# A change to a kernel

A Trainium2 kernel in raw Bass. Each change is traced through the code before it is run; then its result is given, and at the end why.

## The inputs

From the reference program:

~~~python
D_MODEL = 1024
BATCH = 1
SEQ = 512
DEPTH = 2
GRID_W = 64
CTX_LEN = 256
EPS = 1e-6
N_MIXERS = 3
POOL_SLOT, ATTN_SLOT, SGU_SLOT = 0, 1, 2
N_POOL_LAYERS = len(range(POOL_SLOT, DEPTH, N_MIXERS))
N_ATTN_LAYERS = len(range(ATTN_SLOT, DEPTH, N_MIXERS))
N_SGU_LAYERS = len(range(SGU_SLOT, DEPTH, N_MIXERS))
CTX_LAST_READER = max([i for i in range(DEPTH) if i % N_MIXERS == ATTN_SLOT], default=-1)
POOL_WINDOWS = (2, 4, 8, 16)
POOL_GROUPS = len(POOL_WINDOWS)
POOL_CH = D_MODEL // POOL_GROUPS
HEAD_DIM = 64
N_Q_HEADS = D_MODEL // HEAD_DIM
N_KV_HEADS = 4
Q_PER_KV = N_Q_HEADS // N_KV_HEADS
Q_DIM = N_Q_HEADS * HEAD_DIM
KV_DIM = N_KV_HEADS * HEAD_DIM
QKV_DIM = Q_DIM + 2 * KV_DIM
ROPE_THETA = 10000.0
ROPE_AXIS_DIM = HEAD_DIM // 2
Q_BLOCK = 128
CHUNK = 128
SGU_WIDTH = D_MODEL
SGU_CH = 128
SGU_GROUPS = SGU_WIDTH // SGU_CH
N_EXPERT_GROUPS = 4
EXPERTS_PER_GROUP = 4
N_EXPERTS = N_EXPERT_GROUPS * EXPERTS_PER_GROUP
TOPK_IN_GROUP = 2
D_EXPERT = 256
def setup_inputs(seed=0):
    out = dict(first_inputs(seed))
    for name, value in second_inputs(seed + 1).items():
        if name != "x":
            out[name + "_2"] = value
    return out
def setup_inputs(seed=0):
    import zlib
    import numpy as np
    out = dict(_drawn_inputs(seed))
    spreads = {}
    factors = {'norm1_g': 4.539,
     'pool_ls': 3.415,
     'attn_qg': 8.0,
     'attn_kg': 8.0,
     'moe_brg': 20.754,
     'moe_bre': 37.401,
     'norm2_g': 6.733,
     'pool_b': 3.188,
     'ffn_conv_b_2': 20.933,
     'norm_gains_2': 4.614}
    for name, (base, spread) in spreads.items():
        noise = np.random.default_rng([zlib.crc32(name.encode()), seed]).standard_normal(out[name].shape)
        drawn = base * np.exp(spread * noise) if base else spread * noise
        out[name] = __import__('jax').numpy.asarray(drawn.astype(out[name].dtype))
    for name, factor in factors.items():
        out[name] = (out[name] * factor).astype(out[name].dtype)
    return out
~~~

## The kernel

This version passes the check below. Parts that the changes do not touch are left out, as marked.

~~~python
import numpy as np
import concourse.bass as bass
from concourse import mybir
F32 = mybir.dt.float32
F32R = mybir.dt.float32r
BF16 = mybir.dt.bfloat16
I32 = mybir.dt.int32
U32 = mybir.dt.uint32
ALU = mybir.AluOpType
ACT = mybir.ActivationFunctionType
AX = mybir.AxisListType
NB0, NB1 = 27, 23
EPS = 1e-6
NEG = -1e30
CELL = 2048
CELLS = 9
# ... lines 17 to 26 left out
NCST = _lay(CST, [("ident", 128), ("mean", 32), ("sel", 512), ("ones", 128), ("blk", 128), ("ntri", 128), ("nones", 128),
                  ("tris", 128), ("flip", 128), ("rot", 128), ("sbm", 128), ("desc", 4), ("iota", 32),
                  ("one16", 16), ("edge", 64), ("eps", 1)])
PHASES=[]
def build(nc, A):
# ... lines 32 to 36 left out
    class Engine:
# ... lines 38 to 40 left out
        def w(self, *marks):
            for m in marks:
                if m is not None and self.seen.get(m.key, 0) < m.val:
                    if self.queue is None:
                        self.eng.wait_ge(m.sem, m.val)
                    else:
                        self.queue.append(lambda m=m: self.eng.wait_ge(m.sem, m.val))
                    self.seen[m.key] = m.val
            return self
        def d(self, ins):
            ins.then_inc(self.sem, 1)
            self.n += 1
            return Mark(self.sem, self.name, self.n)
# ... lines 54 to 59 left out
        def last(self):
            return Mark(self.sem, self.name, self.n)
    class Dma:
        def __init__(self, name):
            self.sem, self.name, self.n = nc.alloc_semaphore("d_" + name), "d_" + name, 0
        def d(self, ins):
            ins.then_inc(self.sem, 16)
            self.n += 16
            return Mark(self.sem, self.name, self.n)
        def next(self):
            self.n += 16
            return Mark(self.sem, self.name, self.n)
# ... lines 72 to 74 left out
    T, V, S, G, Y = nc.tensor, nc.vector, nc.scalar, nc.gpsimd, nc.sync
    def join(*extra):
        marks = [e.last() for e in (pe, dve, act, pool)]
# ... lines 78 to 95 left out
    ring = sb("ring", CELL * CELLS)
# ... lines 97 to 101 left out
    sq = place("sq", [128, 4, 512], F32)
# ... lines 103 to 107 left out
    RS = place("RS", [128, 5, 2, 1024], F32R, where["ring"] + 4 * CELL * 4)
# ... lines 109 to 111 left out
    PS = nc.alloc_psum_tensor("PS", [128, 8, 512], F32)
    def C(name):
        return cst[:, CST[name][0]:CST[name][0] + CST[name][1]]
# ... lines 115 to 128 left out
    def view(base, off, *shape):
        n = 1
        for s in shape:
            n *= s
        v = base[:, off:off + n]
        names = "abcd"[:len(shape)]
        if len(shape) > 1:
            v = v.rearrange("p (%s) -> p %s" % (" ".join(names), " ".join(names)),
                            **{c: s for c, s in zip(names[1:], shape[1:])})
        return v
    cell_read = [[] for _ in range(CELLS)]
    ring_cells = [CELLS]
    cell_sem = [Dma(f"ring{i}") for i in range(CELLS)]
    sp_list = []
    ring_at = [0]
    class Unit:
        def __init__(self, src, n, reg=None):
            k = -(-n // CELL)
# ... lines 147 to 156 left out
            self.ap = ring[:, self.c * CELL:self.c * CELL + n]
            self.m = cell_sem[self.c].next()
            sp_list.append((waits, self.ap, src, self.m, reg))
        def v(self, *shape):
            return view(ring, self.c * CELL, *shape)
        def free(self, *marks):
            for i in range(self.c, self.c + self.k):
                cell_read[i] = list(marks)
    place_read = [None] * 5
    def split(place, src, loaded, products):
        a = src.shape[1]
        hi, lo = [RS[:, place, x, :].rearrange("p (a n) -> p a n", a=a) for x in range(2)]
        m_hi = act.w(loaded, products).d(S.activation(hi, src, ACT.Copy))
        m_lo = dve.w(loaded, products, m_hi).d(V.tensor_tensor(lo, src, hi.bitcast(F32), ALU.subtract))
        return hi, lo, m_hi, m_lo
    class Stream:
        def __init__(self, units, places):
            self.units, self.places = units, places
            self.todo = [(q, f, i == len(v) - 1) for q, (_, _, v) in enumerate(units) for i, f in enumerate(v)]
# ... lines 176 to 179 left out
    def split_ahead(st):
        while len(st.made) < min(len(st.todo), st.i + st.places):
            q, view_of, last = st.todo[len(st.made)]
# ... lines 183 to 185 left out
            hi, lo, m_hi, m_lo = split(place, view_of(st.u[q]), st.u[q].m, place_read[place])
            if last:
# ... lines 188 to 203 left out
    bank = [[] for _ in range(8)]
    def mm3(out, l, r, start, stop):
        mm(out, l[0], r[0], start, False)
        mm(out, l[0], r[1], False, False)
        return mm(out, l[1], r[0], False, stop)
    def mm(out, l, r, start, stop):
        return T.matmul(out, l, r, start=start, stop=stop, skip_group_check=True)
    d_c, d_v, d_x, d_xc = Dma("c"), Dma("v"), Dma("x"), Dma("xc")
# ... lines 212 to 215 left out
    m_sc = act.w(m_v, m_sc).d(S.activation(sc[:, :, 0:2], VC("cc").rearrange("p (k s) -> p k s", s=2), ACT.Silu))
# ... lines 217 to 219 left out
    d_pw = Dma("pw")
    m_pw = d_pw.next()
    def load_x():
        for X, src, q, s in ((XL, "xT", d_x, 0), (XC, "ctxT", d_xc, 1)):
            m = q.next()
            sp_list.append(([], X[:, :, :], A[src].rearrange("(c p) n -> p c n", p=128), m, None))
# ... lines 226 to 228 left out
    ident = C("ident")
# ... lines 230 to 232 left out
    dve.d(V.tensor_scalar(negm[:, :], C("sbm"), -1.0, -NEG, ALU.add, ALU.mult))
    row_use = [None, None]
    row_n = [0]
    def adaln_rows(layer, n, b):
# ... lines 237 to 242 left out
        for k in range(8):
            for j in range(4):
                i = mm(PS[32 * j:32 * j + 32, b, 0:128], sc[:, k, :], w[:, k, j * 128:(j + 1) * 128], k == 0, k == 7)
        m = pe.d(i)
        u.free(m)
        m = act.w(m, row_use[r]).d(S.activation(adrow[:, r, :], PS[:, b, 0:128], ACT.Copy))
        bank[b] = [m]
        return layer, n, r, m
    def adaln_cols(rows, b):
# ... lines 252 to 254 left out
        bias = VC("bmod", layer * 48 + 4 * n, 4).unsqueeze(2).to_broadcast([128, 4, 2])
        bank[b] = [dve.w(m).d(V.tensor_tensor(mod[:, layer, 4 * n:4 * n + 4, :], cols, bias, ALU.add))]
# ... lines 257 to 274 left out
    sq_use, rs_use, sq_n = [None] * 4, [None, None], [0]
    def sums_begin(s):
        act.d(S.activation(tiny[:, s:s + 1], C("eps"), ACT.Sqrt))
    squared = {}
    def square(s, c, x, ready, on_dve=False):
        i = sq_n[0] % 4
        sq_n[0] += 1
        q = sq[:, i, 0:x.shape[-1]]
        if on_dve:
            m = dve.w(sq_use[i], *ready).d(V.tensor_tensor(q, x, x, ALU.mult))
        else:
            m = act.w(sq_use[i], *ready).d(S.activation(q, x, ACT.Square))
        squared[(s, c)] = i, m
    def sums_add(s, c, n):
        i, m = squared[(s, c)]
        pe.w(m, *(bank[s] if c == 0 else []))
        for j in range(n // 128):
            x = mm(PS[32 * j:32 * j + 32, s, 0:128], C("mean"), sq[:, i, j * 128:(j + 1) * 128], c == 0, c == 7)
        sq_use[i] = pe.d(x)
        return sq_use[i]
    def sums_end(s, n, m):
        G = n // 128
        r = rs[0:32 * G, s, :]
        m = act.w(m, rs_use[s]).d(S.activation(r, PS[0:32 * G, s, 0:128], ACT.Sqrt, bias=C("eps")[0:32 * G, :]))
        bank[s] = [m]
        m = dve.w(m).d(V.reciprocal(r, r))
        pe.w(m, *bank[2 + s])
        for j in range(G):
            x = mm(PS[:, 2 + s, j * 128:(j + 1) * 128], C("sel")[0:32 * G, j * 128:(j + 1) * 128], r, True, True)
        rs_use[s] = pe.d(x)
        return PS[:, 2 + s, 0:n], rs_use[s]
    def rstd(src, n, s, ready, both=False):
        phase('rstd')
        sums_begin(s)
        for c in range(8):
            square(s, c, src(c), ready[c], both and c % 2 == 1)
# ... lines 311 to 315 left out
    def modulated(layer, k, out, streams, rs_=None):
# ... lines 317 to 319 left out
        dve.w(pe.last(), act.last(), dve.last())
        for s in streams:
# ... lines 322 to 324 left out
            for c in range(8):
# ... lines 326 to 329 left out
                marks[s].append(act.w(m1).d(S.activation(o, o, ACT.Identity,
                                                         bias=mod[:, layer, 24 * k + c, s:s + 1])))
# ... lines 332 to 335 left out
    def pool_mixer(rs_, filler):
        phase('pool_mixer')
        PH = HB[:, :].rearrange("p (c n) -> p c n", n=800)
# ... lines 339 to 346 left out
        def windows(g):
            h = 1 << g
            src = PH[:, 2 * g:2 * g + 2, :]
            x = src
# ... lines 351 to 353 left out
            for st in range(g + 1):
                d = 1 << st
                dst = (Sa, Sb)[st % 2]
                m = dve.w(m).d(V.tensor_tensor(dst[:, :, 0:n - d], src[:, :, 0:n - d], src[:, :, d:n], ALU.add))
                n -= d
                src = dst
            dve.w(m)
            for s, (a, o, L) in enumerate(((8, 0, 512), (536, 512, 256))):
                m = dve.d(V.scalar_tensor_tensor(
                    out=PT[:, 2 * g:2 * g + 2, o:o + L], in0=src[:, :, a - h:a - h + L], scalar=0.5 / h,
                    in1=x[:, :, a:a + L], op0=ALU.mult, op1=ALU.subtract))
                E = C("edge")[:, g * 16:g * 16 + 16]
                for at, t, k in ((0, 0, h), (8, L - h + 1, h - 1)):
# ... lines 367 to 369 left out
                    m1 = dve.d(V.tensor_tensor(tmp, src[:, :, a - h + t:a - h + t + k],
# ... lines 371 to 376 left out
        for g in range(4):
            m = ahead[g]
            pe.w(m, m_pw)
            for mo in range(2):
                c = 2 * g + mo
                for s, (o, L, X) in enumerate(((0, 512, XL), (512, 256, XC))):
                    b = 2 + (2 * c + s) % 4
                    pe.w(*bank[b])
                    for k in range(2):
                        i = mm(PS[:, b, 0:L], w[:, g, k, mo * 128:(mo + 1) * 128], PT[:, 2 * g + k, o:o + L],
# ... lines 387 to 389 left out
                    ma = act.w(mp, prev[c % 2]).d(S.activation(y, PS[:, b, 0:L], ACT.Identity,
                                                        scale=plv[:, 0, c, s:s + 1], bias=plv[:, 1, c, s:s + 1]))
                    bank[b] = [ma]
                    mx = pool.w(ma).d(G.tensor_tensor(X[:, c, :], X[:, c, :], y, ALU.add))
# ... lines 394 to 399 left out
    d_xs0 = Dma("xs0")
    d_sc = [Dma(f"sc{i}") for i in range(12)]
    d_xs = [Dma(f"xs_{i}") for i in range(3)]
    d_ys = [Dma(f"ys_{i}") for i in range(2)]
    d_ga = [Dma(f"ga{i}") for i in range(8)]
# ... lines 405 to 408 left out
    def clear_slots(after):
# ... lines 410 to 412 left out
        zero_mark.append(d_xs0.d(S.dma_start(XS.rearrange("(b p) n -> p b n", p=128),
                                             z.unsqueeze(1).to_broadcast([128, NB0, 1024]))))
    def moe(layer, nt, NB, filler, rs_=None):
# ... lines 416 to 424 left out
        for o, n, b in segs:
            x, groups = b - 4, n // 128
            pe.w(*bank[b])
            for k in range(8):
                pe.w(mh[x][k])
                for q in range(groups):
                    i = mm(PS[32 * q:32 * q + 32, b, 0:128], wr[:, k, :], H[:, k, o + q * 128:o + q * 128 + 128],
# ... lines 432 to 436 left out
        for t in range(nt):
# ... lines 438 to 443 left out
            for hf in range(2):
# ... lines 445 to 449 left out
                mt.append(act.w(m).d(S.activation(htok[:, t, hf * 512:(hf + 1) * 512], PS[:, b, :], ACT.Copy)))
# ... lines 451 to 464 left out
        bank[6] = [chain[0]]
# ... lines 466 to 469 left out
        def first_max(x, val, onehot):
            step(V.tensor_reduce(val, x, AX.X, ALU.max))
            step(V.tensor_tensor(onehot, x, bc(val, 2, (nt, 4)), ALU.is_equal))
            step(V.tensor_tensor(onehot, onehot, bc(C("desc"), 1, (nt, 4)), ALU.mult))
# ... lines 474 to 481 left out
        m_gs = act.w(chain[0]).d(S.activation(gs, gs, ACT.Exp))
# ... lines 483 to 488 left out
        step(V.scalar_tensor_tensor(out=e2, in0=O1, scalar=-3e38, in1=ein, op0=ALU.mult, op1=ALU.add))
# ... lines 490 to 492 left out
        m_ex = act.w(chain[0]).d(S.activation(dd, dd, ACT.Exp))
# ... lines 494 to 503 left out
        mm(PS[:, 4, 0:nt * 16], C("tris"), M.rearrange("p t e -> p (t e)"), True, False)
        mm(PS[:, 4, 0:nt * 16], C("ones"), Mc[:, 0:nt, :].rearrange("p t e -> p (t e)"), False, True)
        m_rk = pe.d(mm(PS[:, 5, 0:16], C("ones"), Mc[:, nt, :], True, True))
# ... lines 507 to 519 left out
        step(V.tensor_tensor_scan(end, C("one16"), nbf, 0.0, ALU.mult, ALU.add))
# ... lines 521 to 525 left out
        bank[4] = bank[5] = [chain[0]]
        for i, Si in enumerate((S1, S2)):
# ... lines 528 to 532 left out
        step(V.tensor_tensor(cmpb, bc(end, 1, (NB, 16)), C("iota")[:, 0:NB].unsqueeze(2).to_broadcast([128, NB, 16]),
# ... lines 534 to 542 left out
        for t in range(nt):
            for i in range(2):
                dd_ = d_sc[2 * t + i]
                sc_marks.append(dd_.d(G.indirect_dma_start(
                    XS[:, :], bass.IndirectOffsetOnAxis(slot[:, i, t:t + 1].bitcast(U32), 0), htok[:, t, :], None)))
# ... lines 548 to 554 left out
        sg = [sq[:, i, 0:256] for i in range(2)]
        hd = [sq[:, i, 256:512] for i in range(2)]
# ... lines 557 to 567 left out
        def q_mm(out, l, r, start, stop):
            return lambda: mm(out, l, r, start, stop)
        def q_tr(out, x):
            return lambda: T.transpose(out, x, ident)
        def q_act(out, x, f=ACT.Copy):
            return lambda: S.activation(out, x, f)
        def q_cp(out, x):
            return lambda: V.tensor_copy(out, x)
        def turn(b):
            mks = []
            for hf in range(2):
# ... lines 579 to 585 left out
                dst = xT[b % 2][:, hf * 4:hf * 4 + 4, :].rearrange("p a n -> p (a n)")
                if hf == 0:
                    mk = act.w(m, xT_use.get(b - 2)).qd(q_act(dst, PS[:, k, :]))
                else:
                    mk = dve.w(m, xT_use.get(b - 2)).qd(q_cp(dst, PS[:, k, :]))
# ... lines 591 to 612 left out
        def down(b):
# ... lines 614 to 617 left out
            for hf in range(2):
# ... lines 619 to 623 left out
                dst = yb[b % 2][:, s]
                if hf:
                    mk = dve.w(m, y_use.get(b - 2)).qd(q_cp(dst, PS[:, k, :]))
                else:
                    mk = act.w(m, y_use.get(b - 2)).qd(q_act(dst, PS[:, k, :]))
# ... lines 629 to 635 left out
            act.q(lambda: S.dma_start(XS[b * 128:(b + 1) * 128, :], yb[b % 2]).then_inc(stored.sem, 16))
# ... lines 637 to 649 left out
        def emit(e):
            always = max(i for i, p in enumerate(parts[e]) if p[0] < sure)
# ... lines 652 to 663 left out
            with e.eng.If(r > b):
                for x in queue:
                    x()
            with e.eng.Else():
                skip(e, n0, n1, [stored])
        def tail(e, r, todo):
            if not todo:
                return
            with e.eng.If(r > min(p[0] for p in todo)):
                for p in todo[:12]:
                    step_if(e, r, *p)
                tail(e, r, todo[12:])
            with e.eng.Else():
                skip(e, todo[0][2], todo[-1][3], [p[4] for p in todo])
        def skip(e, n0, n1, stored):
            if n1 > n0:
                e.eng.wait_ge(e.sem, n0)
                e.eng.sem_inc(e.sem, n1 - n0)
            for m in stored:
                if m is not None:
                    e.eng.wait_ge(m.sem, m.val - 16)
                    e.eng.sem_inc(m.sem, 16)
        sure = nt * 2
        load_expert(0)
        load_rows(0)
        load_rows(1)
        load_expert(1)
        part(turn, 0)
        for b in range(NB):
            if b:
                part(turn_hidden, b - 1)
            part(up, b)
            if b + 1 < NB:
                part(turn, b + 1)
            if b:
                part(down, b - 1)
            if b + 2 < NB:
                load_rows(b + 2)
                load_expert(b + 2)
        part(turn_hidden, NB - 1)
        part(down, NB - 1)
        for e in parts:
            emit(e)
        join(y_use[NB - 1], y_use[NB - 2])
        phase('combine')
        ytok = W(0, 6, 1024)
        if layer == 0:
            tables_load()
            tables()
        gb = [W(6144 + i * 1024, 1024) for i in range(8)]
        use = [None] * 4
        issued = []
        tm = []
        for t in range(nt):
            gm = []
            pool.w(use[t % 4])
            for i in range(2):
                n = 2 * (t % 4) + i
                gm.append(d_ga[n].d(G.indirect_dma_start(
                    gb[n], None, XS[:, :], bass.IndirectOffsetOnAxis(slot[:, i, t:t + 1].bitcast(U32), 0))))
            n = 2 * (t % 4)
            m = dve.w(gm[0]).d(V.tensor_scalar(ytok[:, t, :], gb[n], gate[:, 0, t:t + 1], None, ALU.mult))
            use[t % 4] = dve.w(gm[1], m).d(V.scalar_tensor_tensor(
                out=ytok[:, t, :], in0=gb[n + 1], scalar=gate[:, 1, t:t + 1], in1=ytok[:, t, :],
                op0=ALU.mult, op1=ALU.add))
            tm.append(use[t % 4])
            xs_done.extend(gm)
            issued.append(gm[1])
        sp_list.append((issued, None, None, None, None))
        for c in range(8):
            for s in streams:
                X, ts_ = ((XL, range(4)), (XC, range(4, 6)))[s]
                b = (c % 2) * 2 + s
                pe.w(*bank[b], *[tm[t] for t in ts_])
                for i, t in enumerate(ts_):
                    q = T.transpose(PS[:, b, i * 128:(i + 1) * 128], ytok[:, t, c * 128:(c + 1) * 128], ident)
                m = pe.d(q)
                n = len(ts_) * 128
                bank[b] = [dve.w(m).d(V.scalar_tensor_tensor(
                    out=X[:, c, :], in0=PS[:, b, 0:n], scalar=mod[:, layer, 40 + c, s:s + 1], in1=X[:, c, :],
# ... lines 744 to 750 stand in the diff
        st = W(o + 3072 + 1536, 2, 2, 3)
        p_use, t_use, pm, tmk = {}, {}, {}, {}
        rot = [0]
        sm = {}
        def score(u, h):
            sm[(u, h)] = scores(*units_[u], h)
        def most(u, h):
            p, t = units_[u]
            m = sm[(u, h)]
            s3 = PS[:, 2 * h:2 * h + 2, :].rearrange("p a n -> p (a n)")[:, 0:768]
            x = st[:, u % 2, h, :]
            P = Pb[u % 2][h]
            used = p_use.get((u - 2, h))
            if bias is not None:
                b1, b2 = bias(p, t, h)
# ... lines 766 to 771 stand in the diff
            s3, m1, used = sm[(u, h)]
            x = st[:, u % 2, h, :]
            pm[(u, h)] = act.w(m1, used).d(S.activation(Pb[u % 2][h], s3, ACT.Exp, bias=x[:, 0:1], accum_out=x[:, 1:2]))
            if bias is None:
                bank[2 * h] = bank[2 * h + 1] = [pm[(u, h)]]
        def scale(u, h):
            x = st[:, u % 2, h, :]
            m3 = dve.w(pm[(u, h)]).d(V.reciprocal(x[:, 2:3], x[:, 1:2]))
            pm[(u, h)] = dve.w(m3).d(V.tensor_scalar(Pb[u % 2][h], Pb[u % 2][h], x[:, 2:3], None,
                                                                  ALU.mult))
        def turn(u, h):
            mk = []
            for i in range(2):
                b = (4, 5, 7)[rot[0] % 3]
                rot[0] += 1
                pe.w(pm[(u, h)], *bank[b])
                for j in range(3):
                    q = T.transpose(PS[:, b, j * 128:(j + 1) * 128],
                                    Pb[u % 2][h][:, (3 * i + j) * 128:(3 * i + j + 1) * 128], ident)
                m = pe.d(q)
                dst = Tb[h][:, 3 * i:3 * i + 3, :].rearrange("p a n -> p (a n)")
                if i == 0 or bias is not None:
                    k = act.w(m, t_use.get(u - 1)).d(S.activation(dst, PS[:, b, 0:384], ACT.Copy))
                else:
                    k = dve.w(m, t_use.get(u - 1)).d(V.tensor_copy(dst, PS[:, b, 0:384]))
                bank[b] = [k]
                mk.append(k)
            p_use[(u, h)] = m
            tmk[(u, h)] = mk
        def pv(u):
            p, t = units_[u]
            if t == 0:
                pe.w(*bank[6])
            pe.w(*tmk[(u, 0)], *tmk[(u, 1)])
            for n in range(6):
                for h in range(2):
                    i = mm(PS[64 * h:64 * h + 64, 6, t * 128:(t + 1) * 128], values(p, t, n, h), Tb[h][:, n, :],
                           n == 0, n == 5)
            t_use[u] = pe.d(i)
            if t == 3:
                bank[6] = finish(p, t_use[u])
        N = len(units_)
        if before is not None:
            before(0, 4)
        for h in range(2):
            score(0, h)
        for h in range(2):
            most(0, h)
            powers(0, h)
            scale(0, h)
        for u in range(N):
            if u + 1 < N:
                if before is not None:
                    before(u + 1, (4, 5, 7)[rot[0] % 3])
                score(u + 1, 0)
                if bias is None:
                    most(u + 1, 0)
                    powers(u + 1, 0)
            if u:
                pv(u - 1)
            turn(u, 0)
            if u + 1 < N:
                if bias is None:
                    scale(u + 1, 0)
                else:
                    most(u + 1, 0)
                    powers(u + 1, 0)
                score(u + 1, 1)
                if bias is None:
                    most(u + 1, 1)
            turn(u, 1)
            if u + 1 < N:
                if bias is not None:
                    most(u + 1, 1)
                powers(u + 1, 1)
                if bias is not None:
                    scale(u + 1, 0)
                scale(u + 1, 1)
        pv(N - 1)
    d_rope = Dma("rope")
    def attention():
        phase('attention')
        dve.w(*tab_mark)
# ... lines 855 to 859 left out
        m_rope = d_rope.d(S.dma_start(rope, A["rope"]))
        o = 9728
        sq = [W(o + i * 512, 512) for i in range(2)]
# ... lines 863 to 869 left out
        def product(j, it):
            u, w0, src, n, g, rotate, outs, ready = it
# ... lines 872 to 874 left out
            for k in range(8):
                pe.w(ready[k])
                x = mm(PS[:, b, 0:n], w[:, k, w0:w0 + 128], src(k), k == 0, k == 7)
            m = pe.d(x)
            used[u] = m
            hold[j] = act.w(m, hold.get(("sq", j - 2))).d(S.activation(sq[i][:, 0:n], PS[:, b, 0:n], ACT.Square))
        def norm(j, it):
            u, w0, src, n, g, rotate, outs, ready = it
            b, i = (0, 1, 6)[j % 3], j % 2
            pe.w(hold[j], *bank[2 + i])
            m = hold[("sq", j)] = pe.d(mm(PS[:, 2 + i, 0:n], C("blk"), sq[i][:, 0:n], True, True))
            m = act.w(m, hold.get(("rr", j - 2))).d(S.activation(rr[i][:, 0:n], PS[:, 2 + i, 0:n], ACT.Sqrt, bias=C("eps")))
# ... lines 887 to 897 left out
        def turned(j, it):
            u, w0, src, n, g, rotate, outs, ready = it
# ... lines 900 to 904 left out
            m6 = pe.d(mm(PS[:, 4 + i, :], C("rot"), kn[i], True, True))
# ... lines 906 to 917 left out
        for s, (a, n) in enumerate(((0, 512), (512, 256))):
# ... lines 919 to 925 left out
        def v_rows(t):
            b = 7
            pe.w(u.m, *bank[b])
            for k in range(8):
                pe.w(mh[t // 4][k])
                i = mm(PS[:, b, 0:256], HT[:, k, t * 128:(t + 1) * 128], w[:, k, 256:512], k == 0, k == 7)
            m = pe.d(i)
            used[u] = m
            bank[b] = [act.w(m).d(S.activation(Vt[:, t, :], PS[:, b, 0:256], ACT.Copy))]
# ... lines 935 to 949 left out
        def scores(p, t, h):
# ... lines 951 to 953 left out
            mm(PS[:, 2 * h, :], q, K[:, kv, 0:512], True, True)
            return pe.d(mm(PS[:, 2 * h + 1, 0:256], q, K[:, kv, 512:768], True, True))
        def values(p, t, n, h):
            kv = 2 * (p // 4) + h
            return Vt[:, n, kv * 64:kv * 64 + 64]
        out, om = [None], {}
        def finish(p, m):
            om[p] = two_parts(*hs(p), PS[:, 6, :], m)
            return om[p]
        rows = [None]
        def before(u, b):
# ... lines 965 to 973 left out
        place_read[:] = [pe.last()] * 5
        softmax_units([(p, t) for p in range(8) for t in range(4)], scores, None, values, 9728, finish, before)
        sums_begin(0)
        for c in range(8):
# ... lines 978 to 980 left out
            for k in range(8):
                pe.w(*om[k])
                i = mm3(PS[:, b, :], (hi[:, k, :], lo[:, k, :]), hs(k), k == 0, k == 7)
            m = place_read[place] = pe.d(i)
# ... lines 985 to 995 left out
    def normed(i, n, permuted):
        phase('normed')
        R, m = stats(0)
        ready = [m, pe.last(), act.last(), dve.last()]
        ts = [None] * 8
        def rest(c):
            hm[c] = [act.w(ts[c], *ready).d(S.activation(HS[:, c, 0, :], sq[:, c % 4, :], ACT.Copy))]
            e, E = ((pool, G), (dve, V))[c % 2]
            hm[c].append(e.w(*hm[c], ts[c], *ready).d(E.tensor_tensor(HS[:, c, 1, :], sq[:, c % 4, :],
                                                                      HS[:, c, 0, :].bitcast(F32), ALU.subtract)))
            sq_use[c % 4] = hm[c][1]
        for c in range(8):
            x, r, o = XL[:, c, :], R, sq[:, c % 4, :]
# ... lines 1009 to 1011 left out
            dve.w(*ready, sq_use[c % 4])
# ... lines 1013 to 1017 left out
        bank[2] = [ts[7]]
    def hs(k, cols=slice(0, 512)):
        return HS[:, k, 0, cols], HS[:, k, 1, cols]
    def project(st, b):
# ... lines 1022 to 1026 left out
        m = place_read[place] = pe.d(i)
        return m
    def project_rows(st, dst, b0):
        for q in range(4):
# ... lines 1031 to 1040 left out
            m = place_read[place] = pe.d(i)
        for t in range(4):
            bank[b0 + t] = [act.w(m).d(S.activation(dst(t), PS[:, b0 + t, :], ACT.Copy))]
    def project_out(st, kc, src, om):
# ... lines 1045 to 1047 left out
        for c in range(8):
# ... lines 1049 to 1053 left out
            for k in range(kc):
                pe.w(*om[k])
                i = mm3(PS[:, b, :], (hi[:, k, s], lo[:, k, s]), src(k), k == 0, k == kc - 1)
            m = pe.d(i)
            if c % per == per - 1:
                place_read[place] = m
            hm[c] = bank[b] = [act.w(m).d(S.activation(HL[:, c, :], PS[:, b, :], ACT.Copy))]
# ... lines 1061 to 1065 left out
    def add_normed(i, n, permuted, m=None):
# ... lines 1067 to 1071 left out
        for c in range(8):
# ... lines 1073 to 1083 left out
            e, E = ((pool, G), (dve, V))[c % 2]
            xm[0][c] = [e.w(m1, m).d(E.tensor_tensor(x, x, y, ALU.add))]
            an_use[c % 4] = xm[0][c][0]
        bank[2] = [m1]
    def two_parts(hi, lo, src, *ready):
        m = act.w(*ready).d(S.activation(hi, src, ACT.Copy))
        return [m, dve.w(m).d(V.tensor_tensor(lo, src, hi.bitcast(F32), ALU.subtract))]
# ... lines 1091 to 1094 left out
    def stick(st, follow):
# ... lines 1096 to 1099 left out
        q2 = [sq[:, i, :] for i in range(2)]
# ... lines 1101 to 1104 left out
        for i, name in enumerate(("ntri", "nones")):
            m_tr = dve.d(V.tensor_copy(TR[:, i, :], C(name)))
# ... lines 1107 to 1111 left out
        mV = act.last()
        z = [PS[:, 3 * h:3 * h + 3, :].rearrange("p a n -> p (a n)")[:, 0:1280] for h in range(2)]
        qk_m, qk_use, a_m, e_m, tz_use, sp_use, om = {}, {}, {}, {}, {}, {}, {}
        def qk(j):
            i2 = j % 2
            m = project(st, 6)
            mq = act.w(m, qk_use.get(j - 2), *sq_use).d(S.activation(q2[i2], PS[:, 6, :], ACT.Copy, scale=0.125))
# ... lines 1119 to 1126 left out
        def heads(j):
            i2 = j % 2
            pe.w(*qk_m[j])
            for h in range(2):
# ... lines 1131 to 1133 left out
                mm(PS[:, b0, :].rearrange("p (a n) -> p a n", n=128), identb[:, :],
                   negm[:, :].unsqueeze(1).to_broadcast([128, 4, 128]), True, False)
                for n in (1, 2, 3, 0):
                    s, at = slice(n * 128, n * 128 + 128), (n - 1) % 4 * 128
                    mm(PS[:, b0, at:at + 128], k[:, s], q[:, s], False, False)
                mm(PS[:, b0 + 1, 0:128], k[:, 0:128], q[:, 384:512], True, False)
                mm(PS[:, b0 + 1, 128:384], k[:, 0:128], q[:, 128:384], False, False)
                mm(PS[:, b0 + 1, 384:512], k[:, 256:384], q[:, 384:512], False, False)
                mm(PS[:, b0 + 2, 0:128], k[:, 128:256], q[:, 384:512], True, False)
                a_m[h] = pe.d(mm(PS[:, b0 + 2, 128:256], k[:, 128:256], q[:, 256:384], False, False))
            qk_use[j] = a_m[1]
        def powers(j):
            for h in range(2):
                s_ = Sp[h][:, 128:1408]
                if h == 0:
                    m1 = act.w(a_m[h], sp_use.get(h)).d(S.activation(s_, z[h], ACT.Abs))
                else:
                    m1 = dve.w(a_m[h], sp_use.get(h)).d(V.tensor_scalar(
                        s_.bitcast(I32), z[h].bitcast(I32), 0x7fffffff, None, ALU.bitwise_and))
                e_m[h] = act.w(m1).d(S.activation(s_, s_, ACT.Exp, scale=-1.0))
        def softplus(j):
            ms = [None, None]
            for h in range(2):
                s_ = Sp[h]
                m1 = act.w(e_m[h]).d(S.activation(s_[:, 128:1408], s_[:, 128:1408], ACT.Ln, bias=1.0))
                m2 = dve.w(m1, a_m[h]).d(V.scalar_tensor_tensor(
                    out=s_[:, 128:1408], in0=z[h], scalar=0.0, in1=s_[:, 128:1408], op0=ALU.max, op1=ALU.add))
                ms[h] = dve.w(m2).d(V.tensor_tensor(s_[:, 0:128], s_[:, 384:512], s_[:, 1024:1152], ALU.add))
            for h in range(2):
                hi, lo = parts[h]
                m1 = act.w(ms[h], tz_use.get(h)).d(S.activation(hi, Sp[h], ACT.Copy))
                m2 = dve.w(m1).d(V.tensor_tensor(lo, Sp[h], hi.bitcast(F32), ALU.subtract))
                a_m[h] = (m1, m2)
        def sums(j, h):
            b0 = 3 * h
            pe.w(*a_m[h], m_tr)
            nt_, no = TR[:, 0, :], TR[:, 1, :]
            for x in parts[h]:
                mm(PS[:, b0, :], nt_, x[:, 128:640], False, False)
                mm(PS[:, b0 + 1, :], nt_, x[:, 640:1152], False, False)
                mm(PS[:, b0 + 1, :], no, x[:, 0:512], False, False)
                mm(PS[:, b0 + 1, :].rearrange("p (a n) -> p a n", n=256)[:, :, 0:128], no,
                   x[:, 1152:1408].rearrange("p (a n) -> p a n", n=128), False, False)
                mm(PS[:, b0 + 2, 0:256], nt_, x[:, 1152:1408], False, False)
                m = mm(PS[:, b0 + 2, 0:256].rearrange("p (a n) -> p a n", n=128), no,
                       x[:, 0:512].rearrange("p (a n) -> p a n", n=256)[:, :, 0:128], False, False)
            m = pe.d(m)
            sp_use[h] = m
            m1 = act.w(m).d(S.activation(Tz[h], z[h], ACT.Exp))
            for b in range(b0, b0 + 3):
                bank[b] = [m1]
            a_m[h] = (m1,)
        def pv(j, p_m):
            pe.w(mV, *p_m[0], *p_m[1], *bank[7])
            o = [PS[64 * h:64 * h + 64, 7, :] for h in range(2)]
            def v(n, h):
                return Vt[:, n, (2 * j + h) * 64:(2 * j + h) * 64 + 64]
            for n in range(4):
                for h in range(2):
                    at = (n - 1) % 4 * 128
                    mm(o[h][:, n * 128:n * 128 + 128], v(n, h), Tz[h][:, at:at + 128], n == 0, False)
            for n, a, c, L in ((0, 512, 384, 128), (0, 640, 128, 256), (1, 1024, 384, 128), (1, 1152, 256, 128),
                               (2, 896, 384, 128)):
                for h in range(2):
                    i = mm(o[h][:, c:c + L], v(n, h), Tz[h][:, a:a + L], False, n == 2)
            m = pe.d(i)
            tz_use[0] = tz_use[1] = m
        def output(j):
            m = tz_use[0]
            bank[7] = om[j] = two_parts(OR[:, j, :], OL[:, j, :], PS[:, 7, :], m, place_read[3], place_read[4])
        qk(0)
        heads(0)
        powers(0)
        softplus(0)
        qk(1)
        for j in range(8):
            sums(j, 0)
            sums(j, 1)
            p_m = [a_m[0], a_m[1]]
            if j + 1 < 8:
                heads(j + 1)
            pv(j, p_m)
            if j + 1 < 8:
                powers(j + 1)
            output(j)
            if j + 1 < 8:
                softplus(j + 1)
            if j + 2 < 8:
                qk(j + 2)
        for i in range(2):
            sq_use[i] = qk_use[7]
        m_sums = project_out(st, 8, lambda k: (OR[:, k, :], OL[:, k, :]), om)
        place_read[3] = place_read[4] = pe.last()
# ... lines 1227 to 1233 stand in the diff
    def tables_load():
        d_tab.d(S.dma_start(oh[0:33, :], A["onehot"]))
        oh_mark.append(d_tab.d(S.dma_start(rel[0:33, :], A["rel"])))
    def tables():
        pe.w(*oh_mark)
        for i, (g, at, L) in enumerate(((0, 0, 512), (0, 512, 512), (0, 1024, 512), (0, 1536, 256), (1, 1792, 256),
                                        (2, 2048, 256))):
            b = i % 3
            pe.w(*bank[b])
            m = pe.d(mm(PS[0:8, b, 0:L], rel[0:33, g * 8:g * 8 + 8], oh[0:33, at:at + L], True, True))
            bank[b] = [act.w(m).d(S.activation(tb[0:8, at:at + L], PS[0:8, b, 0:L], ACT.Copy))]
        act.w(*bank[b])
        m_tab = d_tab.d(S.dma_start(TAB[:, :], tb[0:8, :]))
        tab_mark.append(m_tab)
    def dilated_stream():
# ... lines 1249 to 1287 stand in the diff
            j = u // 4
            for g in range(3):
                for qk in range(2):
# ... lines 1291 to 1297 stand in the diff
                            pr = slice(64 * h, 64 * h + 64)
# ... lines 1299 to 1306 stand in the diff
            s = slice(t * 128, (t + 1) * 128)
            mm(PS[:, 2 * h, :], q3[:, 0, s], k3[:, 0, h, :], True, True)
            mm(PS[:, 2 * h + 1, 0:128], q3[:, 1, s], k3[:, 1, h, s], True, False)
# ... lines 1310 to 1327 stand in the diff
        m_sums = project_out(st, 4, lambda k: (OT[0][:, k, :], OT[1][:, k, :]), om)
        place_read[3] = place_read[4] = pe.last()
        st = follow()
        add_normed(1, 1, True, m_sums)
        return st
    def ffn_stream(i):
        return begin([(A["ffnu"][i, n], 4096, columns(8, 512)) for n in range(11)] +
                      [(A["ffnd"][i][:, k * 1024:min(k + 4, 22) * 1024], min(4, 22 - k) * 1024,
                         rows(min(4, 22 - k), 1024)) for k in range(0, 22, 4)], 5)
    def ffn(i, st, follow):
        phase('ffn')
        normed(i, 2, False)
        F = W(0, 22, 512)
        fm, f_use = {}, {}
        gu = [[W(11264 + (2 * k + s) * 512, 512) for s in range(2)] for k in range(2)]
        use = {}
        for n in range(11):
            for jj in range(2):
                j = 2 * n + jj
                ms = []
                for s in range(2):
                    b = (2 * j + s) % 4
                    ch = 22 * s + j
                    y = gu[j % 2][s]
                    mp = project(st, b)
                    def cw(tap):
                        return VC("convw", (i * 3 + tap) * 44 + ch, 1)
                    m = act.w(mp, use.get(j - 2)).d(S.activation(y, PS[:, b, :], ACT.Identity, scale=cw(2),
                                                                 bias=VC("convb", i * 44 + ch, 1)))
                    for tap in (1, 0):
                        d = 2 - tap
                        m = dve.w(m, mp).d(V.scalar_tensor_tensor(
                            out=y[:, d:512], in0=PS[:, b, 0:512 - d], scalar=cw(tap), in1=y[:, d:512],
                            op0=ALU.mult, op1=ALU.add))
                    bank[b] = [m]
                    ms.append(m)
                g, uu = gu[j % 2]
                m = act.w(ms[0]).d(S.activation(g, g, ACT.Silu))
                fm[j] = use[j] = dve.w(m, ms[1]).d(V.tensor_tensor(F[:, j, :], g, uu, ALU.mult))
        up = pe.last()
        f2 = {}
        def split_f(k):
            if k < 22:
                f2[k] = two_parts(HS[:, k % 8, 0, :], HS[:, k % 8, 1, :], F[:, k, :], fm[k], up, f_use.get(k - 8))
        for k in range(4):
            split_f(k)
        for k in range(22):
            split_f(k + 4)
            place, hi, lo, m_split = take(st)
            pe.w(m_split, *f2[k])
            for c in range(8):
                if k == 0:
                    pe.w(*bank[c])
                s = slice(c * 128, c * 128 + 128)
                q = mm3(PS[:, c, :], (hi[:, 0, s], lo[:, 0, s]), hs(k % 8), k == 0, k == 21)
                if k == 21:
                    hm[c] = [pe.d(q)]
            m = f_use[k] = place_read[place] = pe.d(q) if k < 21 else hm[7][0]
        for c in range(8):
            if c % 2:
                hm[c] = bank[c] = [dve.w(m, *hm[c]).d(V.tensor_copy(HL[:, c, :], PS[:, c, :]))]
            else:
                hm[c] = bank[c] = [act.w(m, *hm[c]).d(S.activation(HL[:, c, :], PS[:, c, :], ACT.Copy))]
        st = follow()
        add_normed(i, 3, False)
        return st
    adaln_step(0, 0, 6)
    load_x()
    rs_ = {s: stats(s, True) for s in range(2)}
    for n in range(1, 4):
        m_mod = adaln_step(0, n, 6 + n % 2)
    affine(0, 0, m_mod)
    def meanwhile(g):
        for n in range(2 * g + 6, min(2 * g + 8, 12)):
            m_mod = adaln_step(0, n, 6 + n % 2)
        if g == -1:
            pool_gates(m_mod)
        if g == 1:
            affine(0, 1, m_mod)
            clear_slots([])
# ... lines 1408 to 1416 left out
    place_read[:] = [pe.last()] * 5
# ... lines 1418 to 1421 left out
    d_out = Dma("out")
    for q in range(2):
        act.w(*[m for c in range(4 * q, 4 * q + 4) for m in xm[0][c]])
        m = d_out.d(S.dma_start(A["out"].rearrange("(c p) n -> p c n", p=128)[:, 4 * q:4 * q + 4, :],
# ... lines 1426 to 1428 left out
    for waits, dst, src, mark, reg in sp_list:
        if reg is None:
            sp.w(*waits)
            if mark is not None:
                Y.dma_start(dst, src).then_inc(mark.sem, 16)
# ... lines 1434 to 1436 left out
        def load():
            sp.w(*waits)
            x = src
            if table is not None:
                r = Y.value_load(table[0:1, b:b + 1], min_val=0, max_val=31)
                x = src[bass.ds(r, 1), :, :].rearrange("a p n -> (a p) n")
            Y.dma_start(dst, x).then_inc(mark.sem, 16)
# ... lines 1444 to 1460 left out
def _constants():
# ... lines 1462 to 1475 left out
    put("flip", p[:, None] == 127 - p[None, :])
# ... lines 1477 to 1524 left out
def kernel(**inputs):
# ... lines 1526 to 1579 left out
    A = {k: nc.dram_tensor("in_" + k, list(v.shape), F32, kind="ExternalInput").ap() for k, v in arrays.items()}
    A["out"] = nc.dram_tensor("out_x", [1024, 512], F32, kind="ExternalOutput").ap()
    A["xs"] = nc.dram_tensor("xs", [NB0 * 128, 1024], F32, kind="Internal").ap()
    A["tab"] = nc.dram_tensor("tab", [8, 2304], F32, kind="Internal").ap()
# ... lines 1584 to 1586 left out
~~~

## The check

Each version is built for the chip and then run in the instruction-level simulator with its race detector on. The run must end, and the outputs must be finite and agree with the reference within bounds. A version can fail by a data race, a semaphore race, a deadlock, NaN or inf, wrong values, a read of memory that it has not written, or a refusal by the build. The simulator fills memory that was never written with NaN and refuses most reads of bytes that still belong to an earlier tile.

## Change 1, to the kernel above

~~~diff
--- before.py
+++ after.py
@@ -744,7 +744,7 @@
                     op0=ALU.mult, op1=ALU.add))]
                 xm[s][c] = bank[b]
     xs_done, tab_mark = [], []
-    def softmax_units(units_, scores, bias, values, o, finish, before=None):
+    def softmax_units(units_, scores, bias, values, o, finish, before=None, biased=None):
         phase('softmax_units')
         Pb = [[W(o + (2 * i + h) * 768, 768) for h in range(2)] for i in range(2)]
         Tb = [W(o + 3072 + h * 768, 6, 128) for h in range(2)]
@@ -766,6 +766,7 @@
                 dve.w(m, used).d(V.tensor_tensor(P[:, 0:512], s3[:, 0:512], b1, ALU.add))
                 m = dve.d(V.tensor_tensor(P[:, 512:768], s3[:, 512:768], b2, ALU.add))
                 bank[2 * h] = bank[2 * h + 1] = [m]
+                biased(p, t, h, m)
                 s3 = P
             sm[(u, h)] = s3, dve.w(m).d(V.tensor_reduce(x[:, 0:1], s3, AX.X, ALU.max, negate=True)), used
         def powers(u, h):
@@ -1227,7 +1228,7 @@
         st = follow()
         add_normed(0, 1, False, m_sums)
         return st
-    d_tab, d_raw = Dma("tab"), Dma("raw")
+    d_tab, d_raw = Dma("tab"), [Dma(f"raw{i}") for i in range(3)]
     TAB = A["tab"]
     oh, tb, rel = HB[:, 0:2304], HB[:, 2304:4608], HB[:, 4608:4632]
     oh_mark = []
@@ -1249,39 +1250,28 @@
         return begin([(A["dilv"][n], 4096, rows(8, 512)) for n in range(3)] +
                       [(A["dilqk"][n], 4096, columns(8, 512)) for n in range(6)] +
                       [(A["dilo"], 4096, columns(4, 1024))], 2)
+    def blocks(x):
+        return x.rearrange("p (t n) -> p t n", n=128)
     def dilated(st, follow):
         phase('dilated')
         normed(1, 0, True)
         Vt = W(0, 3, 4, 512)
         q3 = W(6144, 3, 512)
         k3 = W(7680, 3, 2, 512)
-        raw = view(sq[:, :, :].rearrange("p a n -> p (a n)"), 0, 9, 128)
-        ZB = view(sq[:, :, :].rearrange("p a n -> p (a n)"), 1152, 2, 2, 128)
-        ZA = view(ring, 6 * CELL, 2, 7, 128)
+        ZT = [view(sq[:, :, :].rearrange("p a n -> p (a n)"), 0, 9, 128)] + [
+            view(ring, 6 * CELL + 1152 * i, 9, 128) for i in range(2)]
         o = 10752
         OT = [RS[:, 3 + i, :, :].rearrange("p b n -> p (b n)").rearrange("p (a n) -> p a n", n=512) for i in range(2)]
         mz = dve.d(V.memset(k3, 0.0))
         for g in range(3):
             project_rows(st, lambda t: Vt[:, g, t, :], 4 * ((g + 1) % 2))
-        raw_use = [list(sq_use)]
-        k_use, z_use, om = [None], [[place_read[2]]], {}
-        raw_m = [None]
+        k_use, om = [None], {}
+        z_use = [list(sq_use), [place_read[2]], [place_read[2]]]
         zm = {}
-        def fetch(j, h):
-            src = bass.AP(TAB.tensor, (2 * j + h) * 2304, [[1, 128], [256, 9], [1, 128]])
-            pool.w(tab_mark[0], *raw_use[0])
-            raw_m[0] = d_raw.d(G.dma_start(raw, src))
-        def flip(j, h):
-            for i, (s0, ns, dst) in enumerate(((0, 4, ZA[:, h, 0:4, :]), (4, 3, ZA[:, h, 4:7, :]), (7, 2, ZB[:, h, :, :]))):
-                pe.w(raw_m[0], *bank[i % 3])
-                m = pe.d(mm(PS[:, i % 3, 0:ns * 128], C("flip"), raw[:, s0:s0 + ns, :].rearrange("p s l -> p (s l)"),
-                            True, True))
-                mf = dve.w(m, *z_use[0]).d(V.tensor_copy(dst.rearrange("p s l -> p (s l)"), PS[:, i % 3, 0:ns * 128]))
-                bank[i % 3] = [mf]
-            zm[h] = mf
-            raw_use[0] = [m]
-            if (j, h) != (3, 1):
-                fetch(j + h, 1 - h)
+        def fetch(i):
+            src = bass.AP(TAB.tensor, i * 2304, [[1, 128], [256, 9], [1, 128]])
+            pool.w(tab_mark[0], *z_use[i % 3])
+            zm[i] = d_raw[i % 3].d(G.dma_start(ZT[i % 3], src))
         def before(u, b):
             if u % 4:
                 return
@@ -1291,7 +1281,8 @@
                     b = 4 + qk
                     m = project(st, b)
                     if qk == 0:
-                        bank[b] = [act.w(m, k_use[0]).d(S.activation(q3[:, g, :], PS[:, b, :], ACT.Copy, scale=0.125))]
+                        bank[b] = [act.w(m, k_use[0]).d(S.activation(
+                            blocks(q3[:, g, :]), blocks(PS[:, b, :])[:, :, ::-1], ACT.Copy, scale=0.125))]
                         kq[0] = bank[b]
                     else:
                         for h in range(2):
@@ -1299,8 +1290,6 @@
                             mk = dve.w(m, mz, k_use[0]).d(V.tensor_copy(k3[pr, g, h, :], PS[pr, b, :]))
                         bank[b] = [mk]
                         kq[0] = kq[0] + [mk]
-                if g:
-                    flip(j, g - 1)
         kq = [None]
         def scores(p, t, h):
             pe.w(*bank[2 * h], *bank[2 * h + 1], *kq[0])
@@ -1310,18 +1299,25 @@
             k_use[0] = pe.d(mm(PS[:, 2 * h + 1, 128:256], q3[:, 2, s], k3[:, 2, h, s], False, True))
             return k_use[0]
         def bias(p, t, h):
-            dve.w(zm[h])
-            return (ZA[:, h, 3 - t:7 - t, :].rearrange("p s l -> p (s l)"),
-                    ZB[:, h, :, :].rearrange("p s l -> p (s l)"))
+            i = 2 * p + h
+            dve.w(zm[i])
+            z = ZT[i % 3]
+            return z[:, 3 - t:7 - t, :].rearrange("p s l -> p (s l)"), z[:, 7:9, :].rearrange("p s l -> p (s l)")
+        def biased(p, t, h, m):
+            i = 2 * p + h
+            if t == 3 and i + 3 < 8:
+                z_use[i % 3] = [m]
+                fetch(i + 3)
         def values(p, t, n, h):
             g, c = ((0, n) if n < 4 else (n - 3, t))
             return Vt[:, g, c, (2 * p + h) * 64:(2 * p + h) * 64 + 64]
         def finish(p, m):
-            om[p] = two_parts(OT[0][:, p, :], OT[1][:, p, :], PS[:, 6, :], m, place_read[3], place_read[4])
-            z_use[0] = [dve.last()]
+            om[p] = two_parts(blocks(OT[0][:, p, :]), blocks(OT[1][:, p, :]), blocks(PS[:, 6, :])[:, :, ::-1], m,
+                              place_read[3], place_read[4])
             return om[p]
-        fetch(0, 0)
-        softmax_units([(j, t) for j in range(4) for t in range(4)], scores, bias, values, o, finish, before)
+        for i in range(3):
+            fetch(i)
+        softmax_units([(j, t) for j in range(4) for t in range(4)], scores, bias, values, o, finish, before, biased)
         place_read[2] = dve.last()
         for i in range(4):
             sq_use[i] = dve.last()
~~~

### Trace

1. The hunks in order.
 - `softmax_units` takes a new argument `biased`.
 - `most` calls `biased(p, t, h, m)` after the two bias adds.
 - `d_raw` becomes three semaphores.
 - `blocks` is a new helper, a `[p, t, 128]` view.
 - `raw`, `ZA`, `ZB` give way to `ZT`, three images of 9×128 floats: one in `sq`, two in `ring` from `6 * CELL`.
 - `flip`, with its matmuls and copies in banks 0 to 2, goes. `fetch(i)` sends the table straight into `ZT[i % 3]`.
 - The q copy reads PSUM with each 128 block reversed.
 - `before` no longer calls `flip`.
 - `bias` reads `ZT`, and `biased` refetches at t = 3.
 - `finish` reverses each block back and no longer sets `z_use`.
 - Three fetches precede the softmax.

2. `biased` argument. The attention call passes `None` as bias, so the `if bias is not None` branch is not entered there and the default `None` is never called. The dilated call passes the function. This hunk holds.

3. Semaphores. Image i uses `d_raw[i % 3]`: 0,3,6 on the first, 1,4,7 on the second, 2,5 on the third. Is a second DMA on one semaphore ever in flight with the first? `fetch(i + 3)` waits on the DVE mark of the add at t = 3. DVE reached that add after `dve.w(zm[i])`, so the earlier DMA had given its full 16. The Trainium skill's DMA page warns about two DMAs in flight sharing a semaphore; here there is only one per semaphore.

4. Reversal. Before, `C("flip")` gave partition p the table row 127 − p. Now the raw row stays at p, and `blocks(PS[:, b, :])[:, :, ::-1]` puts query 127 − p of the block at column p of q3. All three g go through this same line, so `q3[:, 0, s]`, `q3[:, 1, s]` and `q3[:, 2, s]` name the same query order. Score row p is therefore query 127 − p with table row p, which is the old pairing. Bank 6 columns come out reversed per block and `finish` reads them reversed. `two_parts` gives both instructions 3-D shapes `[128, 4, 128]`, and `hi.bitcast(F32)` has the same shape. Both engines may read PSUM in fp32, and the step of −1 stays inside dim 2, not the partition dim. The arithmetic agrees.

5. Table read bounds. The largest offset in row i is 127 + 8·256 + 127 = 2302, below 2304. The row index 0 to 7 fits `TAB` of 8 rows. No overrun.

6. `ZT[0]` in `sq`: floats 0 to 1151 of 2048. `z_use[0] = list(sq_use)` covers the last readers left by `normed`. All later readers are DVE adds, and at the end every `sq_use[i]` becomes `dve.last()`. Closed.

7. `ZT[1]` and `ZT[2]` in `ring`. Offsets in floats: `6 * CELL` = 12288. `ZT[1]` is 12288 to 13439. `ZT[2]` is 13440 to 14591. `RS` starts at cell 4 (float 8192), and each place is 2×1024 = 2048 floats. Place 2 is 12288 to 14335 and place 3 is 14336 to 16383. The old `ZA` took 2·7·128 = 1792 floats, ending at 14079, inside place 2. The two new images need 2304 floats, 256 more than place 2 holds. So `ZT[2]` floats 896 to 1151, exactly slabs 7 and 8, lie on place 3 floats 0 to 255.

8. Who owns place 3? `OT = [RS[:, 3 + i, ...]]` viewed as (a n) with n = 512, so the shared bytes are `OT[0][:, 0, 0:256]`: the high part of pair 0 for the first 256 columns. `finish(0, ...)` writes them.

9. When does that happen against the reads of `ZT[2]`? Image 2 is p = 1, h = 0, units 4 to 7, and it is fetched before the softmax.
 - Loop u = 3: `most(4, 0)` reads slabs 7:9 of `ZT[2]`, still right.
 - Loop u = 4: `pv(3)` has t = 3 and calls `finish(0)`. ACT writes `OT[0][:, 0, :]`, replacing slabs 7 and 8. Then `most(5, 0)` adds those bytes as b2.
 - Loops u = 5 and 6: `most(6, 0)` and `most(7, 0)` do the same.
 Three of four units of pair 1, head 0 get attention outputs in place of the bias on score columns 512 to 767.

10. Is this a race rather than wrong data? For the read in `most(4, 0)`: `powers(4, 0)` makes ACT wait on the `tensor_reduce` mark, later on DVE than the adds, and it comes before `finish(0)` on ACT. So read before write is ordered. For `most(5, 0)`: DVE in `two_parts` waits for the ACT hi mark before the subtract, and the read follows that wait. Ordered too, with the wrong contents.

11. Second damage, the other way. In loop u = 6, `most(7, 0)` has t = 3, i = 2, so `biased` calls `fetch(5)` into `ZT[2]`. That DMA overwrites `OT[0][:, 0, 0:256]`, final since loop 4, with table values. Pool waits on a DVE mark that lies after the ACT write and the lo subtract, so this is ordered. No later code rewrites pair 0: `finish(1)`, `(2)`, `(3)` start at place offsets 512, 1024, 1536. `bias(2, 0, 1)` waits on `zm[5]`, and the later PE work depends on that DVE result, so `project_out` reads the DMA data in order. It multiplies table values as the high part of pair 0, with `OT[1]` holding the old low part.

12. Of the `place_read` marks, the initial `fetch(2)`, which reaches into place 3, waits for `place_read[2]` only. Could it meet an older reader of place 3? The printed `place_read[:] = [pe.last()] * 5` sets all places alike, but its surroundings are left out. The dilated stream has 2 places, so neither place 2 nor 3 is used by its splits. Nothing printed shows an unordered reader.

13. Removed waits: the `flip` waits on banks 0 to 2 go with their writes. `scores` still waits on `bank[2 * h]`, `bank[2 * h + 1]` and `kq`, and `k_use` still guards q3 and k3. No access is left bare.

14. Weighing. Synchronisation, shapes and reversal hold on the printed lines. The overlap of `ZT[2]` with `OT[0][:, 0, 0:256]` is certain on every schedule and is fully ordered, so the detector should have nothing to report, and the bytes are finite and written. The forecast is a completed run with wrong values: three units of pair 1 with a false bias, and half of pair 0's columns replaced by table values before the output projection.

Verdict before the run: it gives wrong values (chance of passing: 4 in 100).

### Result

The version read memory that it had not written, or went out of bounds.

~~~text
RuntimeError: Attempt to read data for sbuf tensor ring_53 (id: 10) accessed memory that's potentially conflicting with
  - RS_64 (line 89, 
~~~

## Trying a fix

Steps 7 to 9 find this fault. The refused read of `ring_53` (id 10) is likely the `b2` operand of `most(5, 0)`, where `ZT[2]` slabs 7 and 8 hold `OT[0]` bytes written through `RS_64`. The message is cut after line 89.

~~~diff
--- before.py
+++ after.py
@@ -1259,6 +1259,8 @@
         q3 = W(6144, 3, 512)
         k3 = W(7680, 3, 2, 512)
-        ZT = [view(sq[:, :, :].rearrange("p a n -> p (a n)"), 0, 9, 128)] + [
-            view(ring, 6 * CELL + 1152 * i, 9, 128) for i in range(2)]
+        flat = sq[:, :, :].rearrange("p a n -> p (a n)")
+        ZT = [(view(flat, 0, 7, 128), view(flat, 896, 2, 128)),
+              (view(ring, 6 * CELL, 7, 128), view(ring, 6 * CELL + 896, 2, 128)),
+              (view(ring, 6 * CELL + 1152, 7, 128), view(flat, 1152, 2, 128))]
         o = 10752
         OT = [RS[:, 3 + i, :, :].rearrange("p b n -> p (b n)").rearrange("p (a n) -> p a n", n=512) for i in range(2)]
@@ -1267,10 +1269,11 @@
             project_rows(st, lambda t: Vt[:, g, t, :], 4 * ((g + 1) % 2))
         k_use, om = [None], {}
-        z_use = [list(sq_use), [place_read[2]], [place_read[2]]]
+        z_use = [list(sq_use), [place_read[2]], list(sq_use) + [place_read[2]]]
         zm = {}
         def fetch(i):
-            src = bass.AP(TAB.tensor, i * 2304, [[1, 128], [256, 9], [1, 128]])
             pool.w(tab_mark[0], *z_use[i % 3])
-            zm[i] = d_raw[i % 3].d(G.dma_start(ZT[i % 3], src))
+            for z, at, n in zip(ZT[i % 3], (0, 7), (7, 2)):
+                src = bass.AP(TAB.tensor, i * 2304 + at * 256, [[1, 128], [256, n], [1, 128]])
+                zm[i] = d_raw[i % 3].d(G.dma_start(z, src))
         def before(u, b):
             if u % 4:
@@ -1302,6 +1305,6 @@
             i = 2 * p + h
             dve.w(zm[i])
-            z = ZT[i % 3]
-            return z[:, 3 - t:7 - t, :].rearrange("p s l -> p (s l)"), z[:, 7:9, :].rearrange("p s l -> p (s l)")
+            za, zb = ZT[i % 3]
+            return za[:, 3 - t:7 - t, :].rearrange("p s l -> p (s l)"), zb.rearrange("p s l -> p (s l)")
         def biased(p, t, h, m):
             i = 2 * p + h
~~~

Place 2 now ends exactly full, 1152 + 896 = 2048 floats, and the other 256 floats sit at `sq` 1152 to 1407, so place 3 belongs to `OT[0]` alone. Two DMAs share each semaphore, but every wait asks for their sum, 32 per image. Image 2 waits for both owners. The reversed views may still hide a fault, since wrong values could not show before; that risk is modest. Chance of passing: 85 in 100.

The patched version passed the check.

The pass confirms that keeping every image out of place 3 ends the refusal, and that the reversed views give right values in the simulator; the patched version was not run on a chip. The patch cures the fault and keeps three images and the removal of `flip`. It gives up the single copy per image: eight table DMAs become sixteen, two on one semaphore at a time. No hunk was tested alone. The printed lines show no other place to mend.

## Why change 1 failed

The deciding rule is the check's own: most reads of bytes that belong to another tile are refused, even when waits order the accesses. Here `finish(0)` writes bytes of `ZT[2]` under `RS`, and `most(5, 0)` then reads them under `ring`. Before the change, `ZA` took 1792 floats of the ring from `6 * CELL` and so stayed inside place 2, while `ZB` lay in `sq`.

By the code a chip would be harmed too: units 5 to 7 would add attention outputs as bias, and `fetch(5)` would overwrite the high part of pair 0's output in columns 0 to 255 (not run).

The trace in hindsight. Steps 7 to 9 reached the real cause with correct numbers, down to `most(5, 0)` as the likely first bad read. Step 14 turned it into the wrong class: "The forecast is a completed run with wrong values". That the bytes are finite and written is true, but the step left out the part of the check that refuses a read by ownership. The printed code shows two names for the memory: `ZT[2]` is a view of `ring`, while `OT` is a view of `RS`, placed at `where["ring"] + 4 * CELL * 4`. Step 10 proved the order and so ruled out a race, but it never asked about ownership. The run therefore stops at the read, before any output can be compared. Step 11's second damage, `fetch(5)` over `OT[0]`, is absent from the patched version, since its ring images end where place 3 begins.

To carry over. When a change enlarges a view laid over another named tensor, compute its last float against the next region's start. If the last write before a read under one name was made under the other, this checker refuses most such reads even when the two are ordered, so the forecast for such a read is that refusal before wrong values.
